# A change to a kernel

A Trainium2 kernel in Tile. Each change is traced through the code before it is run; then its result is given, and at the end why.

## The inputs

From the reference program:

~~~python
D_MODEL = 1024
BATCH = 1
SEQ = 512
DEPTH = 1
HEAD_DIM = 64
N_HEADS_SB = 8
N_HEADS_MB = 8
D_SB = N_HEADS_SB * HEAD_DIM
D_MB = N_HEADS_MB * HEAD_DIM
D_MIX = D_SB + D_MB
D_PLE = 256
SB_QBLOCK = 128
MOBA_BLOCK = 256
MOBA_TOPK = 3
MOBA_QCHUNK = 16
RMS_EPS = 1e-6
kernel_name = "hybrid_stickbreak_moba_layer"
_first_inputs = setup_inputs
_narrow_inputs = setup_inputs
_drawn_inputs = setup_inputs
def setup_inputs(seed: int = 0) -> dict:
    key = jax.random.key(seed)
    ks = jax.random.split(key, 11)
    f32 = jnp.float32
    x = jax.random.normal(ks[0], (BATCH, SEQ, D_MODEL), f32)
    p = jax.random.normal(ks[1], (DEPTH, BATCH, SEQ, D_PLE), f32)
    w_in = jax.random.normal(ks[2], (DEPTH, D_MODEL, 4 * D_MIX), f32) * D_MODEL ** -0.5
    g_mix = 1.0 + 0.02 * jax.random.normal(ks[3], (DEPTH, D_MODEL), f32)
    g_out_sb = 1.0 + 0.02 * jax.random.normal(ks[4], (DEPTH, D_SB), f32)
    g_out_mb = 1.0 + 0.02 * jax.random.normal(ks[5], (DEPTH, D_MB), f32)
    w_out = jax.random.normal(ks[6], (DEPTH, D_MIX, D_MODEL), f32) * D_MIX ** -0.5
    w_ple = jax.random.normal(ks[7], (DEPTH, D_PLE, D_MODEL), f32) * D_PLE ** -0.5
    g_ple = 1.0 + 0.02 * jax.random.normal(ks[8], (DEPTH, D_MODEL), f32)
    w_ple_gate = jax.random.normal(ks[9], (DEPTH, D_MODEL, D_MODEL), f32) * D_MODEL ** -0.5
    g_final = 1.0 + 0.02 * jax.random.normal(ks[10], (D_MODEL,), f32)
    return {"x": x, "p": p, "w_in": w_in, "g_mix": g_mix, "g_out_sb": g_out_sb,
            "g_out_mb": g_out_mb, "w_out": w_out, "w_ple": w_ple, "g_ple": g_ple,
            "w_ple_gate": w_ple_gate, "g_final": g_final}
def setup_inputs(seed=0):
    import zlib
    import numpy as np
    out = dict(_first_inputs(seed))
    spreads = {}
    factors = {'g_mix': 3.78, 'g_out_sb': 8.0, 'g_out_mb': 8.0, 'g_ple': 8.0, 'g_final': 2.927}
    for name, (base, spread) in spreads.items():
        noise = np.random.default_rng([zlib.crc32(name.encode()), seed]).standard_normal(out[name].shape)
        drawn = base * np.exp(spread * noise) if base else spread * noise
        out[name] = jnp.asarray(drawn.astype(out[name].dtype))
    for name, factor in factors.items():
        out[name] = (out[name] * factor).astype(out[name].dtype)
    return out
def setup_inputs(seed=0):
    out = dict(_narrow_inputs(seed))
    wider = {'g_out_sb': 4.62, 'g_out_mb': 4.48, 'g_ple': 12.0, 'g_final': 3.29}
    for name, times in wider.items():
        mean = out[name].mean()
        out[name] = (mean + times * (out[name] - mean)).astype(out[name].dtype)
    return out
def setup_inputs(seed=0):
    import zlib
    import numpy as np
    out = dict(_drawn_inputs(seed))
    spreads = {}
    factors = {}
    for name, (base, spread) in spreads.items():
        noise = np.random.default_rng([zlib.crc32(name.encode()), seed]).standard_normal(out[name].shape)
        drawn = base * np.exp(spread * noise) if base else spread * noise
        out[name] = jnp.asarray(drawn.astype(out[name].dtype))
    for name, factor in factors.items():
        out[name] = (out[name] * factor).astype(out[name].dtype)
    return out
~~~

## The kernel

This version passes the check below. Lines that stand in the diff are not repeated here, as marked.

~~~python
from contextlib import ExitStack
import concourse.bass as bass
import concourse.tile as tile
from concourse import mybir
from concourse.masks import make_identity
from concourse._compat import with_exitstack
F32 = mybir.dt.float32
F32R = mybir.dt.float32r
BF16 = mybir.dt.bfloat16
AF = mybir.ActivationFunctionType
OP = mybir.AluOpType
P = 128
S = 512
DM = 1024
KT = DM // P
HD = 64
NH = 8
NPAIR = 8
DPLE = 256
NT = S // P
EPS = 1e-6
QKS = 0.125
NEG = -1e30
OFF = {3: 0, 2: 512, 0: 896, 1: 1024}
WID = 1280
@with_exitstack
def layer(ctx, tc, x, pT, w_qkz, w_v, gcols, g_final, w_out, w_ple, w_gate, out):
    nc = tc.nc
    cst = ctx.enter_context(tc.tile_pool(name="cst", bufs=1))
    raw = ctx.enter_context(tc.tile_pool(name="raw", bufs=3))
    wu = ctx.enter_context(tc.tile_pool(name="wu", bufs=5))
# ... lines 32 to 44 stand in the diff
    make_identity(nc, idb)
    mskb = cst.tile([P, P], BF16, name="mskb")
    nc.gpsimd.memset(mskb, 0.0)
    nc.gpsimd.affine_select(out=mskb, in_=mskb, compare_op=OP.is_gt, fill=NEG, base=0,
                            pattern=[[-1, P]], channel_multiplier=1)
    ones = cst.tile([P, 1], F32, name="ones")
# ... lines 51 to 166 stand in the diff
            src = ps.rearrange("p t r e d -> p (t r) e d")
# ... lines 168 to 204 stand in the diff
            nc.vector.tensor_tensor_reduce(out=s[:, a:b], in0=sc[:, a:b], in1=bias[:, S - (b - a):], scale=1.0,
# ... lines 206 to 212 stand in the diff
            nc.scalar.activation(w[:, a:b], s[:, a:b], AF.Exp, scale=QKS, bias=nm[:, i:i + 1],
                                 accum_out=l[:, i:i + 1])
        rl = sm.tile([P, NT], F32, name="rl")
        nc.vector.reciprocal(rl, l)
        for i in (3, 2, 0, 1):
# ... lines 218 to 378 stand in the diff
    import concourse.tile as _tile
    from concourse import mybir as _mybir
    from concourse.bass_utils import run_bass_kernel_spmd as _run
    a = {k: _np.asarray(v) for k, v in inputs.items()}
    w_in = a["w_in"][0]
    w8 = w_in.reshape(KT, P, 8, 4, P)
    w_qkz = w8[:, :, [0, 1, 3, 4, 5, 7]].transpose(2, 3, 1, 0, 4).reshape(24, P, KT * P)
    wv = w_in.reshape(2, 4, P, 8, 2, 256)[:, :, :, [2, 6]]
    w_v = wv.transpose(3, 4, 0, 2, 1, 5).reshape(4, 2, P, 4 * 256)
    gcols = _np.concatenate([a["g_mix"][0], a["g_out_sb"][0], a["g_out_mb"][0], a["g_ple"][0]])
    arrays = {
        "x": a["x"][0], "pT": a["p"][0, 0].T.reshape(2, P, S), "w_qkz": w_qkz, "w_v": w_v,
        "gcols": gcols.reshape(3 * KT, P).T, "g_final": a["g_final"], "w_out": a["w_out"][0],
        "w_ple": a["w_ple"][0], "w_gate": a["w_ple_gate"][0],
    }
    arrays = {f"in_{k}_dram": _np.ascontiguousarray(v) for k, v in arrays.items()}
    nc = _bacc.Bacc("TRN2", target_bir_lowering=False, num_devices=1)
    args = [nc.dram_tensor(k, v.shape, _mybir.dt.from_np(v.dtype), kind="ExternalInput").ap()
            for k, v in arrays.items()]
    out = nc.dram_tensor("out_dram", (S, DM), F32, kind="ExternalOutput").ap()
    with _tile.TileContext(nc) as tc:
        layer(tc, *args, out)
    r = _run(nc, [arrays], core_ids=[0])
    return r.results[0]["out_dram"].reshape(1, S, DM)
~~~

## The check

Each version is built for the chip and then run in the instruction-level simulator with its race detector on. The run must end, and the outputs must be finite and agree with the reference within bounds. A version can fail by a data race, a semaphore race, a deadlock, NaN or inf, wrong values, a read of memory that it has not written, or a refusal by the build. The simulator fills memory that was never written with NaN and refuses most reads of bytes that still belong to an earlier tile. Tile gives a tile its slot at its first write; tiles of one tag take their slots in the order in which the code first writes them, while other ready work may be reordered; a deadlock over slots is found when the kernel is built.

## Change 1, to the kernel above

~~~diff
--- before.py
+++ after.py
@@ -32,13 +32,67 @@
     big = ctx.enter_context(tc.tile_pool(name="big", bufs=1))
     yp = ctx.enter_context(tc.tile_pool(name="yp", bufs=1))
     sm = ctx.enter_context(tc.tile_pool(name="sm", bufs=4))
+    at = ctx.enter_context(tc.tile_pool(name="at", bufs=2))
     dram = ctx.enter_context(tc.tile_pool(name="dram", bufs=1, space=bass.MemoryType.DRAM))
-    pj = ctx.enter_context(tc.tile_pool(name="pj", bufs=2, space=bass.MemoryType.PSUM))
-    att = tc.tile_pool(name="att", bufs=2)
-    ap_ = att.__enter__()
-    aps = tc.tile_pool(name="aps", bufs=1, space=bass.MemoryType.PSUM)
-    aps_ = aps.__enter__()
+    pp = ctx.enter_context(tc.tile_pool(name="pp", bufs=1, space=bass.MemoryType.PSUM))
     pl_d = dram.tile([NT, P, DM], F32, name="pl_d")
+    def bank():
+        return pp.tile([P, S], F32, name="pj", bufs=2)
+    def mm(ps, lhsT, rhs, start, stop):
+        tc.keep_in_program_order(nc.tensor.matmul(ps, lhsT=lhsT, rhs=rhs, start=start, stop=stop))
+    def tr(ps, src):
+        tc.keep_in_program_order(nc.tensor.transpose(ps, src, idf))
+    def mul3(ps, ah, al, bh, bl, start, stop):
+        mm(ps, ah, bh, start, False)
+        mm(ps, ah, bl, False, False)
+        mm(ps, al, bh, False, stop)
+    def split(hi, lo, src, scale=None):
+        if scale is None:
+            nc.scalar.copy(hi, src)
+            nc.vector.tensor_sub(lo, src, hi.bitcast(F32))
+        else:
+            nc.scalar.activation(hi, src, AF.Copy, scale=scale)
+            nc.vector.scalar_tensor_tensor(lo, src, scale, hi.bitcast(F32), op0=OP.mult, op1=OP.subtract)
+    def load(src, cut=None):
+        r = raw.tile([P, DM], F32, name="raw")
+        nc.sync.dma_start(r.rearrange("p (k c) -> p k c", k=cut) if cut else r, src)
+        return r
+    def unit(src, cut=None):
+        r = load(src, cut)
+        w = wu.tile([P, 2, DM], F32R, name="wu")
+        split(w[:, 0, :], w[:, 1, :], r)
+        return w
+    def rstd(dst, ss, n, width):
+        t = sm.tile([P, NT], F32, name="rs_t")
+        nc.vector.tensor_scalar(t[:, :width], ss, 1.0 / n, EPS, op0=OP.mult, op1=OP.add)
+        nc.gpsimd.tensor_tensor(dst, t[:, :width], mhalf[:, :width], op=OP.pow)
+    pu = wu.tile([P, 2, 2, S], F32R, name="pu", tag="wu")
+    wp = [wu.tile([P, 2, 2, S], F32R, name=f"wp{n}", tag="wu") for n in range(2)]
+    xs = [None] * NT
+    def load_half(w, k, src):
+        r = raw.tile([P, S], F32, name="rawh", tag="raw")
+        nc.sync.dma_start(r, src)
+        split(w[:, k, 0, :], w[:, k, 1, :], r)
+    def load_x(t):
+        xs[t] = at.tile([P, DM], F32, name=f"xs{t}", tag="A" if t < 2 else "C")
+        nc.sync.dma_start(xs[t], x[t * P:(t + 1) * P, :])
+    def norm_x(t):
+        junk = at.tile([P, WID + 1], F32, name="B", bufs=1)
+        ss = sm.tile([P, 1], F32, name="ss")
+        nc.scalar.activation(junk[:, :DM], xs[t], AF.Square, accum_out=ss)
+        r = sm.tile([P, 1], F32, name="r")
+        rstd(r, ss, DM, 1)
+        nc.vector.tensor_scalar_mul(xs[t], xs[t], r)
+    for k in range(2):
+        load_half(pu, k, pT[k])
+        load_half(wp[0], k, w_ple[k * P:(k + 1) * P, :S])
+    load_x(0)
+    for k in range(2):
+        load_half(wp[1], k, w_ple[k * P:(k + 1) * P, S:])
+    for t in range(1, NT):
+        load_x(t)
+    mhalf = cst.tile([P, NT], F32, name="mhalf")
+    nc.gpsimd.memset(mhalf, -0.5)
     idf = cst.tile([P, P], F32, name="idf")
     make_identity(nc, idf)
     idb = cst.tile([P, P], BF16, name="idb")
@@ -51,116 +105,61 @@
     nc.gpsimd.memset(ones, 1.0)
     zero = cst.tile([P, 1], F32, name="zero")
     nc.gpsimd.memset(zero, 0.0)
-    mhalf = cst.tile([P, NT], F32, name="mhalf")
-    nc.gpsimd.memset(mhalf, -0.5)
     gc = cst.tile([P, 3 * KT], F32, name="gc")
-    rel = ap_.tile([P, S], F32, name="rel", bufs=1)
-    def mm(ps, lhsT, rhs, start, stop):
-        tc.keep_in_program_order(nc.tensor.matmul(ps, lhsT=lhsT, rhs=rhs, start=start, stop=stop))
-    def tr(ps, src):
-        tc.keep_in_program_order(nc.tensor.transpose(ps, src, idf))
-    def mul3(ps, ah, al, bh, bl, start, stop):
-        mm(ps, ah, bh, start, False)
-        mm(ps, ah, bl, False, False)
-        mm(ps, al, bh, False, stop)
-    def split(hi, lo, src, scale=None):
-        if scale is None:
-            nc.scalar.copy(hi, src)
-            nc.vector.tensor_sub(lo, src, hi.bitcast(F32))
-        else:
-            nc.scalar.activation(hi, src, AF.Copy, scale=scale)
-            nc.vector.scalar_tensor_tensor(lo, src, scale, hi.bitcast(F32), op0=OP.mult, op1=OP.subtract)
-    def unit(src, shape, scale=None, name="wu", pool=None):
-        r = raw.tile([P, 1024], F32, name="raw")
-        nc.sync.dma_start(r.rearrange(shape[0], **shape[1]) if shape else r, src)
-        w = (pool or wu).tile([P, 2, 1024], F32R, name=name)
-        split(w[:, 0, :], w[:, 1, :], r, scale)
-        return w
-    def rstd(dst, ss, n, width):
-        t = sm.tile([P, NT], F32, name="rs_t")
-        nc.vector.tensor_scalar(t[:, :width], ss, 1.0 / n, EPS, op0=OP.mult, op1=OP.add)
-        nc.gpsimd.tensor_tensor(dst, t[:, :width], mhalf[:, :width], op=OP.pow)
-    praw = raw.tile([P, 2, S], F32, name="raw")
-    nc.sync.dma_start(praw, pT.rearrange("k p t -> p k t"))
-    pu = wu.tile([P, 2, 2, S], F32R, name="wu")
-    split(pu[:, 0], pu[:, 1], praw)
-    wp = [unit(w_ple[k * P:(k + 1) * P, :], None) for k in range(2)]
-    xs = []
-    for t in range(NT):
-        xt = ap_.tile([P, DM], F32, name="A" if t < 2 else "C")
-        nc.sync.dma_start(xt, x[t * P:(t + 1) * P, :])
-        xs.append(xt)
     nc.sync.dma_start(gc, gcols)
-    def w_unit(u):
-        return unit(w_qkz[u], None)
-    def v_units(g):
-        return [unit(w_v[g, h], None) for h in range(2)]
+    rel = at.tile([P, S], F32, name="rel", bufs=1)
     nc.gpsimd.iota(rel, pattern=[[1, S]], base=-384, channel_multiplier=-1,
                    allow_small_or_imprecise_dtypes=True)
     nc.gpsimd.affine_select(out=rel, in_=rel, compare_op=OP.is_ge, fill=NEG, base=384,
                             pattern=[[-1, S]], channel_multiplier=1)
-    xn = []
-    for t in range(NT):
-        junk = ap_.tile([P, WID + 1], F32, name="B", bufs=1)
-        ss = sm.tile([P, 1], F32, name="ss")
-        nc.scalar.activation(junk[:, :DM], xs[t], AF.Square, accum_out=ss)
-        r = sm.tile([P, 1], F32, name="r")
-        rstd(r, ss, DM, 1)
-        nc.vector.tensor_scalar_mul(xs[t], xs[t], r)
-    for t in range(NT):
-        for n in range(2):
-            ps = pj.tile([P, S], F32, name="pj")
-            for k in range(2):
-                mul3(ps, pu[:, 0, k, t * P:(t + 1) * P], pu[:, 1, k, t * P:(t + 1) * P],
-                     wp[k][:, 0, n * S:(n + 1) * S], wp[k][:, 1, n * S:(n + 1) * S], k == 0, k == 1)
-            pt = ap_.tile([P, S], F32, name="tmp")
-            nc.scalar.copy(pt, ps)
-            nc.sync.dma_start(pl_d[t, :, n * S:(n + 1) * S], pt)
+    UNIT = {"q": 0, "k": 4, "z": 8}
     hT = [big.tile([P, KT, S], F32R, name="hTh"), big.tile([P, KT, S], F32R, name="hTl")]
-    for k in range(KT):
-        ps = aps_.tile([P, S], F32, name="tp", bufs=2)
-        for t in range(NT):
-            nc.tensor.transpose(ps[:, t * P:(t + 1) * P], xs[t][:, k * P:(k + 1) * P], idf)
-        split(hT[0][:, k, :], hT[1][:, k, :], ps, gc[:, k:k + 1])
-    def proj(w):
+    Q, K, V, O, W, szg, acc, yh, yl = {}, {}, {}, {}, {}, {}, {}, {}, {}
+    units = {}
+    def fetch(item):
+        kind, a = item
+        if kind in UNIT:
+            units[item] = [unit(w_qkz[12 * (a // 4) + UNIT[kind] + a % 4])]
+        elif kind == "v":
+            units[item] = [unit(w_v[a, h]) for h in range(2)]
+        else:
+            half, n = a
+            units[item] = [unit(w_out[(4 * half + 2 * u) * P:(4 * half + 2 * u + 2) * P, n * S:(n + 1) * S].rearrange(
+                "(k p) c -> p k c", p=P), cut=2) for u in range(2)]
+    def proj_step(ps, w, k):
         wv = w.rearrange("p a (k c) -> p a k c", c=P)
-        ps = pj.tile([P, S], F32, name="pj")
-        for k in range(KT):
-            mul3(ps, wv[:, 0, k, :], wv[:, 1, k, :], hT[0][:, k, :], hT[1][:, k, :],
-                 k == 0, k == KT - 1)
-        return ps
-    def proj_q(w):
-        ps = proj(w)
-        Q = [ap_.tile([P, S], F32R, name=f"Q{e}") for e in range(2)]
+        mul3(ps, wv[:, 0, k, :], wv[:, 1, k, :], hT[0][:, k, :], hT[1][:, k, :], k == 0, k == KT - 1)
+    def end_q(ps, pr):
+        Q[pr] = [at.tile([P, S], F32R, name=f"Q{e}") for e in range(2)]
         for e in range(2):
             hi, lo = slice(e * HD, (e + 1) * HD), slice((1 - e) * HD, (2 - e) * HD)
-            nc.scalar.copy(Q[e][hi], ps[hi])
-            nc.vector.tensor_sub(Q[e][lo], ps[hi], Q[e][hi].bitcast(F32))
-        return Q
-    def proj_k(w):
-        ps = proj(w)
-        K = [ap_.tile([P, S], F32R, name=f"K{e}") for e in range(2)]
-        KL = ap_.tile([P, S], F32R, name="KL")
+            nc.scalar.copy(Q[pr][e][hi], ps[hi])
+            nc.vector.tensor_sub(Q[pr][e][lo], ps[hi], Q[pr][e][hi].bitcast(F32))
+    def end_k(ps, pr):
+        Kh = [at.tile([P, S], F32R, name=f"K{e}") for e in range(2)]
+        KL = at.tile([P, S], F32R, name="KL")
+        K[pr] = (Kh, KL)
         for e in range(2):
             hi, lo = slice(e * HD, (e + 1) * HD), slice((1 - e) * HD, (2 - e) * HD)
-            nc.scalar.copy(K[e][hi], ps[hi])
-            nc.scalar.copy(K[e][lo], ps[hi])
-            nc.vector.tensor_sub(KL[hi], ps[hi], K[e][hi].bitcast(F32))
-        return K, KL
-    szg = {}
-    def proj_z(w, pr):
-        ps = proj(w)
-        sg = ap_.tile([P, S], F32, name="tmp")
+            nc.scalar.copy(Kh[e][hi], ps[hi])
+            nc.scalar.copy(Kh[e][lo], ps[hi])
+            nc.vector.tensor_sub(KL[hi], ps[hi], Kh[e][hi].bitcast(F32))
+    def end_z(ps, pr):
+        sg = at.tile([P, S], F32, name="tmp")
         nc.scalar.activation(sg, ps, AF.Sigmoid)
         szg[pr] = yp.tile([P, S], F32, name=f"szg{pr}", tag=f"y{pr}")
         nc.vector.scalar_tensor_tensor(szg[pr], ps, gc[:, KT + pr:KT + pr + 1], sg, op0=OP.mult, op1=OP.mult)
-    def proj_v(ws):
-        v = ap_.tile([P, NT, 2, 4, HD], F32R, name="v")
+    END = {"q": end_q, "k": end_k, "z": end_z}
+    def run_v(g):
+        ws = units.pop(("v", g))
+        v = V[g] = at.tile([P, NT, 2, 4, HD], F32R, name="v")
         for h in range(2):
-            ps = pj.tile([P, 2, 2, 2, HD], F32, name="pj")
+            ps = bank().rearrange("p (t r e d) -> p t r e d", t=2, r=2, e=2)
             for tt in range(2):
                 t = 2 * h + tt
                 for k in range(KT):
+                    if k % 2 == 0:
+                        yield
                     wv = ws[k // 4].rearrange("p a (k c) -> p a k c", c=256)
                     mul3(ps[:, tt], hT[0][:, k, t * P:(t + 1) * P], hT[1][:, k, t * P:(t + 1) * P],
                          wv[:, 0, k % 4, :], wv[:, 1, k % 4, :], k == 0, k == KT - 1)
@@ -168,37 +167,136 @@
             vv = v[:, 2 * h:2 * h + 2].rearrange("p t r b d -> p (t r) b d")
             nc.scalar.copy(vv[:, :, 0::3, :], src)
             nc.vector.tensor_sub(vv[:, :, 1:3, :], src, vv[:, :, 0::3, :].bitcast(F32))
-        return v
-    def scores(e, Q, K, KL, mask):
-        sc = aps_.tile([P, 3 * S], F32, name="sc")
+    def out_step(ps, half, t, n, k, start, stop):
+        w = units[("o", (half, n))][k // 2]
+        y, ts_, cs = 4 * half + k, slice(t * P, (t + 1) * P), slice(k % 2 * S, (k % 2 + 1) * S)
+        mul3(ps, yh[y][:, ts_], yl[y][:, ts_], w[:, 0, cs], w[:, 1, cs], start, stop)
+    x2, r_o = [None], [None, None]
+    def end_out(ps, half, t, n):
+        ns = slice(n * S, (n + 1) * S)
+        nc.vector.scalar_tensor_tensor(x2[0][:, t, ns], ps, r_o[half][:, t:t + 1], x2[0][:, t, ns],
+                                       op0=OP.mult, op1=OP.add)
+    def run_out(half, n):
+        for t in range(NT):
+            ps = bank()
+            for k in range(4):
+                yield
+                out_step(ps, half, t, n, k, k == 0, k == 3)
+            end_out(ps, half, t, n)
+    def run_proj(kind, pr):
+        ps = bank()
+        w, = units.pop((kind, pr))
+        for k in range(KT):
+            yield
+            proj_step(ps, w, k)
+        END[kind](ps, pr)
+    def run(item):
+        kind, a = item
+        return run_v(a) if kind == "v" else run_out(*a) if kind == "o" else run_proj(kind, a)
+    items = [(i[0], int(i[1])) for i in
+             "v0 z0 q1 k1 z1 q2 k2 v1 q3 k3 z2 z3 z4 z5 q4 k4 z6 z7 v2 q5 k5 q6 k6 v3 q7 k7".split()]
+    items += [("o", (0, 0)), ("o", (0, 1))]
+    later = [("o", (1, 0)), ("o", (1, 1))]
+    hooks = {}
+    def stream():
+        fetch(items[0])
+        for i, it in enumerate(items):
+            for nxt in (items + later)[i + 1:i + 3]:
+                if nxt not in units:
+                    fetch(nxt)
+            if it in hooks:
+                hooks[it]()
+            yield from run(it)
+    steps = [0]
+    fs = stream()
+    def F(n):
+        for _ in range(n):
+            next(fs, None)
+            steps[0] += 1
+    def F_to(n):
+        F(max(0, n - steps[0]))
+    def ple(t, n):
+        ps = bank()
+        for k in range(2):
+            mul3(ps, pu[:, k, 0, t * P:(t + 1) * P], pu[:, k, 1, t * P:(t + 1) * P],
+                 wp[n][:, k, 0, :], wp[n][:, k, 1, :], k == 0, k == 1)
+        pt = at.tile([P, S], F32, name="tmp")
+        if n:
+            nc.scalar.copy(pt, ps)
+        else:
+            nc.vector.tensor_copy(pt, ps)
+        nc.sync.dma_start(pl_d[t, :, n * S:(n + 1) * S], pt)
+    tb = [pp.tile([P, S], F32, name="tp", bufs=2) for _ in range(2)] + [pp.tile([P, S], F32, name="av")]
+    sc3 = pp.tile([P, 3 * S], F32, name="sc")
+    tb += [sc3[:, i * S:(i + 1) * S] for i in range(3)]
+    def tr_x(t, ks):
+        for k in ks:
+            tr(tb[k][:, t * P:(t + 1) * P], xs[t][:, k * P:(k + 1) * P])
+    def end_x(k):
+        split(hT[0][:, k, :], hT[1][:, k, :], tb[k], gc[:, k:k + 1])
+    for t in range(NT):
+        ple(t, 0)
+    norm_x(0)
+    fetch(("q", 0))
+    fetch(("k", 0))
+    ple(0, 1)
+    norm_x(1)
+    ple(1, 1)
+    tr_x(0, range(6))
+    norm_x(2)
+    ple(2, 1)
+    tr_x(1, range(6))
+    ple(3, 1)
+    norm_x(3)
+    tr_x(2, range(6))
+    tr_x(3, range(6))
+    for k in range(6):
+        end_x(k)
+    next(fs)
+    pq, pk = bank(), bank()
+    wq, wk = units.pop(("q", 0))[0], units.pop(("k", 0))[0]
+    for k in range(KT):
+        proj_step(pq, wq, k)
+        proj_step(pk, wk, k)
+        if k in (1, 2):
+            tb.append(pp.tile([P, S], F32, name="tp", bufs=2))
+            for t in range(NT):
+                tr_x(t, [k + 5])
+            end_x(k + 5)
+    end_q(pq, 0)
+    end_k(pk, 0)
+    def scores(h):
+        pr, e = divmod(h, 2)
+        q_, (Kh, KL) = Q[pr][e], K[pr]
+        sc = pp.tile([P, 3 * S], F32, name="sc")
         hi = slice(e * HD, (e + 1) * HD)
         for i in (3, 2, 0, 1):
             n = P * (i + 1)
             o = sc[:, OFF[i]:OFF[i] + n]
             q = slice(i * P, (i + 1) * P)
-            nc.tensor.matmul(o, lhsT=Q[e][:, q], rhs=K[e][:, :n], start=True, stop=False)
-            nc.tensor.matmul(o, lhsT=Q[e][hi, q], rhs=KL[hi, :n], start=False, stop=not mask)
-            if mask:
-                nc.tensor.matmul(o[:, i * P:], lhsT=idb, rhs=mskb, start=False, stop=True)
+            mm(o, q_[:, q], Kh[e][:, :n], True, False)
+            mm(o, q_[hi, q], KL[hi, :n], False, h >= NH)
+            if h < NH:
+                mm(o[:, i * P:], idb, mskb, False, True)
         return sc
-    def front_sb(e, Q, K, KL):
-        sc = scores(e, Q, K, KL, True)
-        keep = ap_.tile([P, WID], F32, name="A")
+    def front_sb(h):
+        sc = scores(h)
+        keep = at.tile([P, WID], F32, name="A")
         nc.scalar.activation(keep, sc[:, :WID], AF.Sigmoid, scale=-QKS)
-        w = ap_.tile([P, WID], F32, name="C")
+        w = at.tile([P, WID], F32, name="C")
         nc.scalar.activation(w, sc[:, :WID], AF.Sigmoid, scale=QKS)
-        inc = ap_.tile([P, WID + 1], F32, name="B", bufs=1)
+        inc = at.tile([P, WID + 1], F32, name="B", bufs=1)
         for i in (3, 2, 0, 1):
             a, b = OFF[i], OFF[i] + P * (i + 1)
             nc.vector.tensor_tensor_scan(inc[:, a:b][:, ::-1], keep[:, a:b][:, ::-1],
                                          zero.to_broadcast([P, b - a]), 1.0, op0=OP.mult, op1=OP.add)
         nc.vector.tensor_mul(w[:, :WID - 1], w[:, :WID - 1], inc[:, 1:WID])
         return w
-    def front_mb(e, h, Q, K, KL):
-        bias = ap_.tile([P, S], F32, name="bias")
-        nc.vector.tensor_scalar_mul(bias, rel, 2.0 ** -(h + 1) / QKS)
-        sc = scores(e, Q, K, KL, False)
-        s = ap_.tile([P, WID], F32, name="A")
+    def front_mb(h):
+        bias = at.tile([P, S], F32, name="bias", bufs=1)
+        nc.vector.tensor_scalar_mul(bias, rel, 2.0 ** -(h - NH + 1) / QKS)
+        sc = scores(h)
+        s = at.tile([P, WID], F32, name="A")
         m = sm.tile([P, NT], F32, name="m")
         for i in (3, 2, 0, 1):
             a, b = OFF[i], OFF[i] + P * (i + 1)
@@ -206,7 +304,7 @@
                                            scalar=-3e38, op0=OP.add, op1=OP.max, accum_out=m[:, i:i + 1])
         nm = sm.tile([P, NT], F32, name="nm")
         nc.vector.tensor_scalar_mul(nm, m, -QKS)
-        w = ap_.tile([P, WID], F32, name="C")
+        w = at.tile([P, WID], F32, name="C")
         l = sm.tile([P, NT], F32, name="l")
         for i in (3, 2, 0, 1):
             a, b = OFF[i], OFF[i] + P * (i + 1)
@@ -218,161 +316,223 @@
             a, b = OFF[i], OFF[i] + P * (i + 1)
             nc.vector.tensor_scalar_mul(w[:, a:b], w[:, a:b], rl[:, i:i + 1])
         return w
-    def back(e, hh, w, v, o):
-        av = aps_.tile([P, S], F32, name="av")
-        done = 0
-        for js in ((0,), (1, 3), (2,)):
-            tp = aps_.tile([P, S], F32, name="tp", bufs=2)
-            c, at = 0, {}
-            for j in js:
-                at[j] = c
-                for i in range(j, NT):
-                    nc.tensor.transpose(tp[:, c:c + P], w[:, OFF[i] + j * P:OFF[i] + (j + 1) * P], idf)
-                    c += P
-            ph = ap_.tile([P, S], F32R, name="ph", bufs=4)
-            plo = ap_.tile([P, S], F32R, name="plo", bufs=4)
-            split(ph[:, :c], plo[:, :c], tp[:, :c])
-            for j in js:
+    def front(h):
+        W[h] = front_sb(h) if h < NH else front_mb(h)
+    JS = ((0,), (1, 3), (2,))
+    wt = {}
+    def trans(h, c):
+        w = W[h]
+        tp = pp.tile([P, S], F32, name="tp", bufs=2)
+        n, off = 0, {}
+        for j in JS[c]:
+            off[j] = n
+            for i in range(j, NT):
+                tr(tp[:, n:n + P], w[:, OFF[i] + j * P:OFF[i] + (j + 1) * P])
+                n += P
+        ph = at.tile([P, S], F32R, name="ph", bufs=3)
+        plo = at.tile([P, S], F32R, name="plo", bufs=3)
+        split(ph[:, :n], plo[:, :n], tp[:, :n])
+        wt[c] = ph, plo, off
+    def sums(h, c):
+        v, hh = V[h // 4], h % 4
+        if c == 0:
+            wt["av"] = pp.tile([P, S], F32, name="av")
+        av = wt["av"]
+        ph, plo, off = wt[c]
+        for part in (ph, plo):
+            for j in JS[c]:
                 n = S - j * P
-                for part in (ph, plo):
-                    nc.tensor.matmul(av[:, j * P:], lhsT=v[:, j, hh // 2, :, :].rearrange("p b d -> p (b d)")[
-                        :, (hh % 2) * P:(hh % 2 + 1) * P], rhs=part[:, at[j]:at[j] + n],
-                        start=done == 0, stop=done == 7)
-                    done += 1
-        a, b = slice(e * HD, (e + 1) * HD), slice((1 - e) * HD, (2 - e) * HD)
-        t = ap_.tile([P, S], F32, name="tmp")
-        nc.scalar.copy(t[a], av[b])
-        nc.vector.tensor_add(o[a], av[a], t[a])
-    acc, yh, yl = {}, {}, {}
+                mm(av[:, j * P:], v[:, j, hh // 2, :, :].rearrange("p b d -> p (b d)")[
+                    :, (hh % 2) * P:(hh % 2 + 1) * P], part[:, off[j]:off[j] + n],
+                    c == 0 and part is ph, c == 2 and part is plo)
+        if c == 2:
+            pr, e = divmod(h, 2)
+            if e == 0:
+                O[pr] = at.tile([P, S], F32, name="o")
+            o = O[pr]
+            a, b = slice(e * HD, (e + 1) * HD), slice((1 - e) * HD, (2 - e) * HD)
+            t = at.tile([P, S], F32, name="tmp")
+            nc.scalar.copy(t[a], av[b])
+            nc.vector.tensor_add(o[a], av[a], t[a])
+            if e:
+                pair_end(pr, o)
     def pair_end(pr, o):
         half = pr // 4
         if pr % 4 == 0:
             acc[half] = yp.tile([P, S], F32, name=f"acc{half}")
             nc.scalar.activation(acc[half], o, AF.Square)
         else:
-            sq = ap_.tile([P, S], F32, name="tmp")
+            sq = at.tile([P, S], F32, name="tmp")
             nc.scalar.activation(sq, o, AF.Square)
             nc.vector.tensor_add(acc[half], acc[half], sq)
         nc.vector.tensor_mul(o, o, szg[pr])
-        yh[pr] = yp.tile([P, S], F32R, name="yh", bufs=5)
+        yh[pr] = yp.tile([P, S], F32R, name="yh", bufs=7)
         yl[pr] = yp.tile([P, S], F32R, name=f"yl{pr}", tag=f"y{pr}")
         split(yh[pr], yl[pr], o)
     def row_scale(half):
-        ps = pj.tile([P, S], F32, name="pj")
+        ps = pp.tile([P, S], F32, name="av")
         for t in range(NT):
-            nc.tensor.matmul(ps[:, t:t + 1], lhsT=acc[half][:, t * P:(t + 1) * P], rhs=ones, start=True, stop=True)
-        r = yp.tile([P, NT], F32, name=f"r{half}")
-        rstd(r, ps[:, :NT], 512, NT)
-        return r
-    def out_units(half):
-        return [unit(w_out[(4 * half + k) * P:(4 * half + k + 1) * P, :], None) for k in range(4)]
-    def out_part(half, t, n, wo):
-        ps = pj.tile([P, S], F32, name="pj")
-        ts_, ns = slice(t * P, (t + 1) * P), slice(n * S, (n + 1) * S)
+            mm(ps[:, t:t + 1], acc[half][:, t * P:(t + 1) * P], ones, True, True)
+        r_o[half] = yp.tile([P, NT], F32, name=f"r{half}")
+        rstd(r_o[half], ps[:, :NT], 512, NT)
+    wg = {}
+    def gate_unit(k, hi, lo):
+        r = load(w_gate[k * P:(k + 1) * P, :])
+        g = gc[:, 2 * KT + k:2 * KT + k + 1]
+        if len(hi) == 1:
+            split(hi[0], lo[0], r, g)
+            wg[k] = [(hi[0][:, n * S:(n + 1) * S], lo[0][:, n * S:(n + 1) * S]) for n in range(2)]
+        else:
+            for n in range(2):
+                split(hi[n], lo[n], r[:, n * S:(n + 1) * S], g)
+            wg[k] = [(hi[n], lo[n]) for n in range(2)]
+    def start_out():
+        x2[0] = big.tile([P, NT, DM], F32, name="x2", tag="hTh")
+        nc.sync.dma_start(x2[0], x.rearrange("(t p) d -> p t d", p=P))
+        row_scale(0)
+        w = big.tile([P, 2, 2, DM], F32R, name="wg01", tag="hTl")
+        for k in range(2):
+            gate_unit(k, [w[:, k, 0, :]], [w[:, k, 1, :]])
+        w = at.tile([P, 2, DM], F32R, name="wg2", tag="v")
+        gate_unit(2, [w[:, 0, :]], [w[:, 1, :]])
+    hooks[("o", (0, 0))] = start_out
+    TARGET = [22, 42, 62, 82, 102, 122, 142, 162, 178, 194, 206, 218, 232, 246, 258, 266]
+    for h in range(2 * NH):
+        if h == 0:
+            front(0)
+        else:
+            b = h - 1
+            trans(b, 0)
+            F(1)
+            front(h)
+            F(1)
+            trans(b, 1)
+            F(2)
+            sums(b, 0)
+            trans(b, 2)
+            F(2)
+            sums(b, 1)
+            F(2)
+            sums(b, 2)
+        F_to(TARGET[h])
+    held = {}
+    def hold(t, n, ps):
+        held[t, n] = ps
+        for k in range(3):
+            yield
+            out_step(ps, 1, t, n, k, k == 0, False)
+    def part():
+        sc = pp.tile([P, 3 * S], F32, name="sc")
+        yield from hold(1, 0, sc[:, :S])
+        yield from hold(1, 1, sc[:, S:2 * S])
+        yield from hold(2, 0, sc[:, 2 * S:])
+        yield from hold(0, 0, bank())
+        yield from hold(0, 1, bank())
+    ps_ = part()
+    next(ps_)
+    def G(n):
+        while n and steps[0] < 272:
+            F(1)
+            n -= 1
+        for _ in range(n):
+            next(ps_, None)
+    b = 2 * NH - 1
+    trans(b, 0)
+    G(2)
+    trans(b, 1)
+    G(2)
+    sums(b, 0)
+    trans(b, 2)
+    G(3)
+    sums(b, 1)
+    sums(b, 2)
+    G(7)
+    row_scale(1)
+    G(100)
+    for k, tags in ((3, ("wu",)), (4, ("Q0", "Q1", "K0", "K1")), (5, ("Q0", "Q1", "K0", "K1")), (6, ("KL", "KL", "y0", "y1")),
+                    (7, ("y2", "y3", "rel", "bias"))):
+        if len(tags) == 1:
+            w = wu.tile([P, 2, DM], F32R, name="wg3", tag="wu")
+            gate_unit(k, [w[:, 0, :]], [w[:, 1, :]])
+        else:
+            w = [(yp if g[0] == "y" else at).tile([P, S], F32R, name=f"wg{k}{i}", tag=g,
+                                                  **({"bufs": 1} if g in ("rel", "bias") else {}))
+                 for i, g in enumerate(tags)]
+            gate_unit(k, w[:2], w[2:])
+    gf = at.tile([P, DM], F32, name="gf", tag="B", bufs=1)
+    nc.sync.dma_start(gf, g_final.rearrange("(o d) -> o d", o=1).broadcast_to([P, DM]))
+    def finish(t, n):
+        ps = held[t, n]
+        out_step(ps, 1, t, n, 3, False, True)
+        end_out(ps, 1, t, n)
+    def whole(t, n):
+        ps = bank()
         for k in range(4):
-            mul3(ps, yh[4 * half + k][:, ts_], yl[4 * half + k][:, ts_], wo[k][:, 0, ns], wo[k][:, 1, ns],
-                 k == 0, k == 3)
-        return ps
-    def qk_units(pr):
-        b = 12 * (pr // 4) + pr % 4
-        return lambda: w_unit(b), lambda: w_unit(b + 4)
-    def z_unit(pr):
-        return w_unit(12 * (pr // 4) + 8 + pr % 4)
-    QK, V, O, W = {}, {}, {}, {}
-    def do_qk(pr):
-        uq, uk = qk_units(pr)
-        wq = uq()
-        wk = uk()
-        QK[pr] = (proj_q(wq), *proj_k(wk))
-    def do_v(g):
-        V[g] = proj_v(v_units(g))
-    def do_z(pr):
-        proj_z(z_unit(pr), pr)
-    def front(h):
-        pr, e = divmod(h, 2)
-        Q, (K, KL) = QK[pr][0], QK[pr][1:]
-        W[h] = front_sb(e, Q, K, KL) if h < NH else front_mb(e, h - NH, Q, K, KL)
-    def do_back(h):
-        pr, e = divmod(h, 2)
-        if e == 0:
-            O[pr] = ap_.tile([P, S], F32, name="o")
-        back(e, h % 4, W.pop(h), V[h // 4], O[pr])
-        if e:
-            pair_end(pr, O[pr])
-    fill = {
-        0: [(do_v, 0), (do_z, 0)], 1: [(do_qk, 1)], 2: [(do_z, 1), (do_z, 2)], 3: [(do_qk, 2)],
-        4: [(do_v, 1)], 5: [(do_qk, 3), (do_z, 3)], 6: [(do_z, 4), (do_z, 5), (do_z, 6)],
-        7: [(do_z, 7), (do_qk, 4), (do_v, 2)], 8: [], 9: [(do_qk, 5)], 10: [(do_v, 3)], 11: [(do_qk, 6)],
-        12: [], 13: [(do_qk, 7)], 14: [], 15: [],
-    }
-    do_qk(0)
-    for h in range(2 * NH):
-        front(h)
-        if h:
-            do_back(h - 1)
-        for f, a in fill[h]:
-            f(a)
-    x2 = big.tile([P, NT, DM], F32, name="hTh")
-    xr = big.tile([P, NT, DM], F32, name="hTl")
-    nc.sync.dma_start(xr, x.rearrange("(t p) d -> p t d", p=P))
-    r_sb = row_scale(0)
-    wo = out_units(0)
-    for t in range(NT):
-        for n in range(2):
-            ps = out_part(0, t, n, wo)
-            ns = slice(n * S, (n + 1) * S)
-            nc.vector.scalar_tensor_tensor(x2[:, t, ns], ps, r_sb[:, t:t + 1], xr[:, t, ns], op0=OP.mult, op1=OP.add)
-    do_back(2 * NH - 1)
-    aps.__exit__(None, None, None)
-    att.__exit__(None, None, None)
-    tl = ctx.enter_context(tc.tile_pool(name="tl", bufs=2))
-    tps = ctx.enter_context(tc.tile_pool(name="tps", bufs=2, space=bass.MemoryType.PSUM))
-    gf = tl.tile([P, DM], F32, name="gf", bufs=1)
-    nc.sync.dma_start(gf, g_final.rearrange("(o d) -> o d", o=1).broadcast_to([P, DM]))
-    wo = out_units(1)
-    tlw = ctx.enter_context(tc.tile_pool(name="tlw", bufs=7))
-    wg = [unit(w_gate[k * P:(k + 1) * P, :], None, gc[:, 2 * KT + k:2 * KT + k + 1], "wg" if k < 7 else "wu", tlw if k < 7 else wu)
-          for k in range(KT)]
-    r_mb = row_scale(1)
-    def x2_tile(t):
-        for n in range(2):
-            ps = out_part(1, t, n, wo)
-            ns = slice(n * S, (n + 1) * S)
-            nc.vector.scalar_tensor_tensor(x2[:, t, ns], ps, r_mb[:, t:t + 1], x2[:, t, ns], op0=OP.mult, op1=OP.add)
+            yield
+            out_step(ps, 1, t, n, k, k == 0, k == 3)
+        end_out(ps, 1, t, n)
+    def rest():
+        for t, n in ((1, 0), (1, 1), (2, 0)):
+            yield
+            finish(t, n)
+        for t, n in ((2, 1), (3, 0), (3, 1)):
+            yield from whole(t, n)
+    rs = rest()
+    def R(n):
+        for _ in range(n):
+            next(rs, None)
     def rms2(t):
-        junk = tl.tile([P, DM], BF16, name="junk", bufs=1)
+        junk = at.tile([P, DM], BF16, name="junk", tag="o")
         ss = sm.tile([P, 1], F32, name="ss")
-        nc.scalar.activation(junk, x2[:, t, :], AF.Square, accum_out=ss)
+        nc.scalar.activation(junk, x2[0][:, t, :], AF.Square, accum_out=ss)
         r = sm.tile([P, 1], F32, name="r2")
         rstd(r, ss, DM, 1)
         return r
-    def gate_tile(t):
+    H2 = {}
+    def h2(t, c):
+        if c == 0:
+            H2[t] = [at.tile([P, KT, P], F32R, name=f"h2{i}", tag="AC"[i]) for i in range(2)]
+        tp = pp.tile([P, 4, P], F32, name="tp2", tag="tp", bufs=2)
+        for k in range(4):
+            tr(tp[:, k, :], x2[0][:, t, (4 * c + k) * P:(4 * c + k + 1) * P])
+        split(H2[t][0][:, 4 * c:4 * c + 4, :], H2[t][1][:, 4 * c:4 * c + 4, :], tp)
+    def gate_steps(t, n, ps, ks):
+        for k in ks:
+            mul3(ps, H2[t][0][:, k, :], H2[t][1][:, k, :], wg[k][n][0], wg[k][n][1], k == 0, k == KT - 1)
+    def end_gate(t, n, ps, r, pt):
+        ns = slice(n * S, (n + 1) * S)
+        gs = at.tile([P, S], F32, name="tmp")
+        nc.scalar.activation(gs, ps, AF.Sigmoid, scale=r)
+        nc.vector.tensor_mul(gs, gs, pt)
+        nc.vector.tensor_add(x2[0][:, t, ns], x2[0][:, t, ns], gs)
+    finish(0, 0)
+    finish(0, 1)
+    next(rs)
+    R(7)
+    h2(0, 0)
+    h2(0, 1)
+    R(100)
+    gb = pp.tile([P, 3, S], F32, name="gb", tag="sc")
+    at_b = 0
+    for t in range(NT):
         r = rms2(t)
-        hh = tl.tile([P, 2, KT, P], F32R, name="h2")
-        for c in range(2):
-            tp = tps.tile([P, 4, P], F32, name="tp2")
-            for k in range(4):
-                nc.tensor.transpose(tp[:, k, :], x2[:, t, (4 * c + k) * P:(4 * c + k + 1) * P], idf)
-            split(hh[:, 0, 4 * c:4 * c + 4, :], hh[:, 1, 4 * c:4 * c + 4, :], tp)
-        pt = tl.tile([P, DM], F32, name="pl")
-        nc.sync.dma_start(pt, pl_d[t])
+        pt = [at.tile([P, S], F32, name="pl", tag="ph", bufs=3) for n in range(2)]
+        for n in range(2):
+            nc.sync.dma_start(pt[n], pl_d[t, :, n * S:(n + 1) * S])
+        for n in range(2):
+            ps = gb[:, at_b % 3, :]
+            at_b += 1
+            gate_steps(t, n, ps, range(4))
+            if t + 1 < NT:
+                h2(t + 1, n)
+            gate_steps(t, n, ps, range(4, KT))
+            end_gate(t, n, ps, r, pt[n])
+        r3 = rms2(t)
         for n in range(2):
             ns = slice(n * S, (n + 1) * S)
-            ps = tps.tile([P, S], F32, name="pg")
-            for k in range(KT):
-                mul3(ps, hh[:, 0, k, :], hh[:, 1, k, :], wg[k][:, 0, ns], wg[k][:, 1, ns], k == 0, k == KT - 1)
-            gs = tl.tile([P, S], F32, name="gs")
-            nc.scalar.activation(gs, ps, AF.Sigmoid, scale=r)
-            nc.vector.tensor_mul(gs, gs, pt[:, ns])
-            nc.vector.tensor_add(x2[:, t, ns], x2[:, t, ns], gs)
-        r3 = rms2(t)
-        ot = tl.tile([P, DM], F32, name="pl")
-        nc.vector.scalar_tensor_tensor(ot, x2[:, t, :], r3, gf, op0=OP.mult, op1=OP.mult)
-        nc.sync.dma_start(out[t * P:(t + 1) * P, :], ot)
-    for t in range(NT):
-        x2_tile(t)
-    for t in range(NT):
-        gate_tile(t)
+            ot = at.tile([P, S], F32, name="ot", tag="plo", bufs=3)
+            nc.vector.scalar_tensor_tensor(ot, x2[0][:, t, ns], r3, gf[:, ns], op0=OP.mult, op1=OP.mult)
+            nc.sync.dma_start(out[t * P:(t + 1) * P, ns], ot)
 def kernel(**inputs):
     import numpy as _np
     import concourse.bacc as _bacc
~~~

### Trace

1. Hunks in order.
 - Pools: `att`, `aps` and `pj` go. `at` (bufs=2) and `pp` (PSUM: pj×2, tp×2, av×1, sc of 3 banks) come in, and all matmuls and transposes pass through `mm`/`tr`.
 - Preamble: `pu`, `wp`, `xs` and `mhalf` move. Halves load through tag `raw` into tag `wu`.
 - Projections become generators (`run_v`, `run_proj`, `run_out`) driven by `stream()`, `F` and `F_to`, with `hooks`.
 - `back` is cut into `trans`/`sums`. `av` lives from `sums(h,0)` to `sums(h,2)`.
 - `row_scale` moves from tag `pj` to tag `av`, and `yh` goes to bufs=7.
 - The tail reuses tags `hTh`, `hTl`, `v`, `Q*`, `K*`, `KL`, `y*`, `rel`, `bias`, `A`, `C`, `ph`, `plo`, `o`, `sc`.

2. PSUM space. pj 2 + tp 2 + av 1 + sc 3 = 8 banks. `tp2` and `gb` reuse `tp` and `sc`. The Trainium skill gives 8 banks of 2 KiB per partition, so it is exactly full.

3. SBUF space, bytes per partition.
 - cst: 512+256+256+32+32+32+96 = 1216. raw 12288. wu 5×8192 = 40960. big 32768.
 - yp: 16384+4096+14336+64 = 34880. sm: 8 names × 4 × 32 = 1024.
 - at: A 10240, C 10240, B 5152, tmp 4096, rel 2048, Q/K/KL 20480, v 16384, bias 2048, ph 6144, plo 6144, o 4096 = 87072.
 - The sum is 210208. The skill's 224−16 KiB leaves about 208 KiB, so about 2,600 bytes remain.

4. Start-up `wu` slots. `pu`, `wp0`, `wp1`, q0, k0 fill five. `next(fs)` then fetches v0 (2), z0 and q1. The first three take the slots of `pu`/`wp` once the `ple` matmuls end. Must q1 wait on something behind it? It needs q0 or k0 released by the `pq`/`pk` matmuls, which need `hT` splits only; those can be scheduled past the blocked q1 split. No cycle.

5. Start-up PSUM. `tb` takes both `tp` banks, `av` and three `sc` banks. `tb[6]` and `tb[7]` take `tp` again after `end_x(0)` and `end_x(1)`, both earlier in the code. `pq` and `pk` take both `pj` banks; the v0 bank is created earlier in the code but first written after `end_q`/`end_k`. The transposes do not accumulate and lie in other banks than `pq`/`pk`. This holds.

6. Generator arithmetic. `run_v` yields 2·2·4 = 16, `run_proj` 8, `run_out` 16. Cumulative yields: v0 16, z0 24, q1 32, k1 40, z1 48, q2 56, k2 64, v1 80, q3 88, k3 96, z2 104, z3 112, z4 120, z5 128, q4 136, k4 144, z6 152, z7 160, v2 176, q5 184, k5 192, q6 200, k6 208, v3 224, q7 232, k7 240, o(0,0) 256, o(0,1) 272. The uncounted `next(fs)` reaches yield 1, so call number n of `F` reaches yield n+1.

7. Are the producers ahead of the consumers? An item with total C is complete once `steps` ≥ C. `front(2)` comes after step 42 and needs k1 at 40. `front(10)` comes after 194 and needs 192. `front(14)` comes after 246 and needs 240. `sums(8,0)` comes after 178 and needs v2 at 176. `sums(12,0)` comes after 232 and needs v3 at 224. The `szg` tiles are early too. Every name is written before its read.

8. When does the hook fire? `hooks[("o", (0, 0))] = start_out` runs as `stream` passes from k7 to o(0,0), that is in `F` call number 240, which moves from yield 240 to yield 241.
 - Iteration h=12 ends with `F_to(TARGET[12])`, 232 (its own eight calls end at 218+8 = 226).
 - Iteration h=13, b=12: `trans(b, 0)`, F(1) → 233; `front(13)`, F(1) → 234; `trans(b, 1)`, F(2) → 236; `sums(b, 0)`, `trans(b, 2)`, F(2) → 238; `sums(b, 1)`, F(2) → 239, 240; then `sums(b, 2)`.
 - Call 240 is thus the second of the last `F(2)`, between `sums(12, 1)` and `sums(12, 2)`.

9. What does `start_out` do at that point? It calls `row_scale(0)`, whose first line is `ps = pp.tile([P, S], F32, name="av")`, and then `mm(ps[:, t:t + 1], ...)`.
 - Tag `av` has one slot (pool bufs=1). `sums(12, 0)` made `wt["av"]` and wrote it; `sums(12, 1)` added to it.
 - Head 12's tile still has accessors to come: the `sums(12, 2)` matmuls, `nc.scalar.copy(t[a], av[b])` and `nc.vector.tensor_add(o[a], av[a], t[a])`. Its slot is released only after these.

10. Could the scheduler run `sums(12, 2)` first? Both sides go through `mm`, which wraps each matmul in `tc.keep_in_program_order`. The `row_scale(0)` matmuls precede the `sums(12, 2)` matmuls in the code, so they must issue first. They cannot issue, because their first write needs the `av` slot. The slot needs `sums(12, 2)`, which stands behind them. That is a closed cycle, independent of timing.

11. Does an earlier call fire the hook? Only the plain `next(fs)` and `F` advance `fs`, and the count in step 6 matches 272 in `G`, so the position is fixed. Other uses of `av` do not overlap: `tb[2]` ends before head 0, and `row_scale(1)` comes after `sums(15, 2)`.

12. Remaining places. `x2` and `wg01` wait on `hTh`/`hTl`, whose last readers are k7's matmuls, earlier in the code. `wg2` takes v2's slot, last read by head 11. `yh[7]` needs `yh[0]`, and step 272 is reached in the `G(3)` before `sums(15, 2)`. No second fault is seen there.

13. Weighing. The single `av` slot, asked for in the middle of head 12's accumulation with the PE order pinned, is certain on every schedule. The build is expected to find the cycle over slots before anything runs, so the forecast is a deadlock.

Verdict before the run: it deadlocks (chance of passing: 4 in 100).

### Result

The version deadlocked.

~~~text
DeadlockException: Deadlock detected!
Tile bias_2757 (needed by I-2758, InstTensorScalarPtr from kernel.py::297) is waiting for a slot of tag 'bias' (without tag= or offset=, a tile's tag is its name) of pool 'at' (bufs=1); all of that tag's slots are held by bias_2629.
Tile av_2567 (needed by I-2568, InstMatmult from kernel.py::42) is waiting for a slot of tag 'av' (without tag= or offset=, a tile's tag is its name) of pool 'pp' (bufs=1); all of that tag's slots are held by av_2520.
Tile wu_2562 (needed by I-2563, InstTensorCopy from kernel.py::51) is waiting for a slot of tag 'wu' (without tag= or offset=, a tile's tag is its name) of pool 'wu' (bufs=5); all of that tag's slots are held by wu_2392, wu_2397, wu_2450, wu_2455, wu_2557.
Tile raw_2966 (needed by I-2967, InstDMACopy from kernel.py::58) is waiting for a slot of tag 'raw' (without tag= or offset=, a tile's tag is its name) of pool 'raw' (bufs=3); all of that tag's slots are held by raw_2560, raw_2728, raw_2733.
If the tiles on a line above must be live at the same time, raise bufs= for their tag or give some of them another tag.
  line 559, in kernel: with _tile.TileContext(nc) as tc:
~~~

## Trying a fix

Steps 8 to 10 found this fault: `av_2567` is the tile of `row_scale(0)`, and `av_2520` is head 12's open accumulator, holding the only `av` slot. `row_scale` needs a bank that no open sum holds; `bank()` gives one at both calls.

~~~diff
--- before.py
+++ after.py
@@ -371,5 +371,5 @@
         split(yh[pr], yl[pr], o)
     def row_scale(half):
-        ps = pp.tile([P, S], F32, name="av")
+        ps = bank()
         for t in range(NT):
             mm(ps[:, t:t + 1], acc[half][:, t * P:(t + 1) * P], ones, True, True)
~~~

At the hook, q7 and k7 have ended their `pj` tiles, so `row_scale(0)` gets a slot without waiting for `sums(12, 2)`. `row_scale(1)` follows eight steps of `part`, all in `sc`; the two held `pj` banks come later, and one only waits for `rstd`. PSUM stays at 8 banks. The `bias`, `wu` and `raw` waits should clear behind it. A race or slot fault in the tail, so far unreached, is the main risk. Chance of passing: 82 in 100.

The patched version passed the check.

The pass confirms that the slot cycle is gone and that the tail, which the first run never reached, also passes; the patched version was not run on a chip. The patch cures the fault. It gives up the move of `row_scale` to `av`, also for `row_scale(1)`, which runs after `sums(15, 2)` and was not at fault. The sum now shares `pj` with the output stream, so a later bank can wait for `rstd`.

## Why change 1 failed

A tile keeps its slot until its last use. While all slots of a tag are held, the first write of another tile of that tag must not be ordered ahead of the uses that would free one; here the tag had one slot and `mm` pinned the matmuls. The rule comes from the stated slot behaviour, the code's `mm` and the message. Before the change, `row_scale` drew on `pj`, apart from `av`.

On a chip. The build stops while the instructions are being ordered, so no program exists and nothing reaches a chip.

The trace in hindsight. The forecast was right. Steps 8 to 10 decided it: the hook's position in call 240, the second request on the one-slot `av`, and the pinned matmul order. Recounting the yields (240 through k7, 272 in all), the `TARGET` entries and the SBUF sum of 210208 bytes gives the same numbers.

Step 10 takes the effect of `tc.keep_in_program_order` from its name, since its body is not printed; the message fits that reading. The conclusions of steps 4, 5 and 12 (the `wu` slots at start-up, the early banks, the reuse of `hTh` and `v`) are borne out for the check by the patched version, which keeps those lines and passes.

To carry over. When work is interleaved through generators and hooks, count the exact call at which each hook fires, and check that no tag it requests has all its slots held by tiles whose remaining uses are ordered behind the hook's own instructions.
